# A change to a kernel

A Trainium2 kernel in raw Bass. Each change is traced through the code before it is run; then its result is given, and at the end why.

## The inputs

From the reference program:

~~~python
D_MODEL = 1024
BATCH = 1
SEQ = 512
DEPTH = 1
CHUNK = 64
EPS = 1e-6
N_BRANCH = 2
CONV_DIM = D_MODEL
CONV_WIDTH = 3
SSM_EXPAND = 2
D_SSM = SSM_EXPAND * D_MODEL
SSM_HEAD_DIM = 64
SSM_HEADS = D_SSM // SSM_HEAD_DIM
SSM_GROUPS = 8
SSM_STATE = 128
SSM_CONV_WIDTH = 4
SSM_CONV_DIM = D_SSM + 2 * SSM_GROUPS * SSM_STATE
DT_MIN = 1e-3
DT_MAX = 1e-1
D_FF = 4 * D_MODEL
N_MOD = 6
GRID_W = 64
CTX_LEN = 256
N_MIXERS = 3
D_FF_2 = 4 * D_MODEL
N_DIRS = 2
GLA_HEADS = 4
GLA_DK = D_MODEL // 2
GLA_DV = D_MODEL
GLA_HK = GLA_DK // GLA_HEADS
GLA_HV = GLA_DV // GLA_HEADS
GLA_IN = 2 * GLA_DK + 2 * GLA_DV
GLA_GATE_RANK = 16
GLA_TAU = 16.0
GLA_CHUNK = 64
MLSTM_HEADS = 4
MLSTM_INNER = 2 * D_MODEL
MLSTM_HD = MLSTM_INNER // MLSTM_HEADS
MLSTM_QKV_BLOCK = 4
MLSTM_N_BLOCKS = MLSTM_INNER // MLSTM_QKV_BLOCK
MLSTM_CONV = 4
MLSTM_CHUNK = 64
POOL_WINDOWS = (2, 4, 8, 16)
POOL_GROUP = D_MODEL // len(POOL_WINDOWS)
_drawn_inputs = setup_inputs
def setup_inputs(seed=0):
    out = dict(first_inputs(seed))
    for name, value in second_inputs(seed + 1).items():
        if name != "x":
            out[name + "_2"] = value
    return out
def setup_inputs(seed=0):
    import zlib
    import numpy as np
    out = dict(_drawn_inputs(seed))
    spreads = {}
    factors = {'ssm_conv_b': 8.0,
     'd_skip': 6.867,
     'ssm_norm_w': 3.193,
     'c_ctx_2': 3.812,
     'ada_b_2': 3.274,
     'norm1_g_2': 6.783,
     'norm2_g_2': 19.283,
     'gla_b_a_2': 5.661,
     'gla_g_head_2': 8.0,
     'final_g_2': 7.805}
    for name, (base, spread) in spreads.items():
        noise = np.random.default_rng([zlib.crc32(name.encode()), seed]).standard_normal(out[name].shape)
        drawn = base * np.exp(spread * noise) if base else spread * noise
        out[name] = jnp.asarray(drawn.astype(out[name].dtype))
    for name, factor in factors.items():
        out[name] = (out[name] * factor).astype(out[name].dtype)
    return out
~~~

## The kernel

This version passes the check below. Parts that the changes do not touch are left out, as marked.

~~~python
import concourse.bass as bass
from concourse import mybir
from contextlib import ExitStack
P = 128
D = 1024
T = 512
TC = 256
TA = T + TC
KT = D // P
SSM_GROUPS = 8
HEADS = 32
CH = 128
NCH = T // CH
# ... lines 14 to 87 left out
CCOL, _at = {}, 0
for _n, _w in CONSTS:
    CCOL[_n] = _at
    _at += _w
NCON = _at
# ... lines 93 to 98 left out
def build(nc, xT, ctxT, units, w_dt, w_a1, w_a2, ada1, ada2, params, consts, gconsts, outT):
    f32, f32r, i32 = mybir.dt.float32, mybir.dt.float32r, mybir.dt.int32
    ALU, ACT = mybir.AluOpType, mybir.ActivationFunctionType
    scratch = nc.dram_tensor("decay_rows", (2, HEADS, T), f32, kind="Internal").ap()
    ctx = ExitStack()
    with ctx:
# ... lines 105 to 109 left out
            def take(self, name, shape, dt=f32):
                n = 4
                for s in shape[1:]:
                    n *= s
                t = nc.alloc_sbuf_tensor_at(name, shape, dt, offset=self.at)
                self.at += (n + 31) // 32 * 32
                assert self.at <= self.end, (name, self.at, self.end)
                return t
        def sem(name):
            return ctx.enter_context(nc.semaphore(name))
        keep = Region(base, 7648)
        par = keep.take("par", [P, NPAR])
        con = keep.take("con", [P, NCON])
# ... lines 123 to 137 left out
        RV = ureg.end
# ... lines 139 to 144 left out
        RT = mreg.end
        WORK = end - RT
# ... lines 147 to 157 left out
        sr = Region(RT, WORK)
        pads = sr.take("pads", [P, 2, T + 3])
        bc = sr.take("bc", [P, 2, 2, T])
        xs = sr.take("xs", [P, 2, T])
        YS, ES = sr.at, sr.at + 8192 + 4096
        ys = sr.take("ys", [P, 2, 2, T])
        zs = sr.take("zs", [P, 2, T])
        es = sr.take("es", [P, NCH, 4, CH])
        eac = sr.take("eac", [P, 2, T])
# ... lines 167 to 173 stand in the diff
        slabs = [nc.alloc_sbuf_tensor_at(f"slab{i}", [P, 2 * D], f32, offset=at) for i, at in
                 enumerate([RU + 8192 * i for i in range(4)] + [RV + 40960 + 8192 * i for i in range(3)] + [YS])]
        macc = nc.alloc_sbuf_tensor_at("macc", [P, 2 * D], f32, offset=ES)
        xdt = v14.take("xdt", [P, 2, 256])
        xend = v14.take("xend", [P, 2, 256])
        v14l = Region(RV + 32768 + 14 * 2048, 4096)
# ... lines 180 to 185 stand in the diff
        aring = cr.take("aring", [P, ARING, 512])
        CT = cr.at
        ccx = cr.take("ccx", [P, T + 2])
        ccs = cr.take("ccs", [P, T])
        ct = cr.take("ct", [P, T])
        cy = cr.take("cy", [P, T])
# ... lines 192 to 229 left out
        wa1 = early.take("wa1", [P, KT * P])
        csq = early.take("csq", [P, 2, TC])
        cacc = early.take("cacc", [P, TC])
        crs = early.take("crs", [P, TC])
        psum = [ctx.enter_context(nc.psum_tensor(f"bank{i}", [P, T], f32)) for i in range(8)]
# ... lines 235 to 241 stand in the diff
        epsilons = con[:, CCOL["epsilons"]:CCOL["epsilons"] + 128]
        def pc(name, j=0):
            return par[:, PCOL[name] + j:PCOL[name] + j + 1]
        def pcd(name, j):
            return par[:, bass.ds(PCOL[name] + j, 1)]
        sgs = Region(RV + 8 * 2048, 16384).take("sgs", [P, KT, T])
        w_loaded = [sem(f"w_loaded{i}") for i in range(RAW)]
        w_hi = sem("w_hi")
        w_split = sem("w_split")
        unit_done = sem("unit_done")
        bank_free = [sem(f"bank_free{i}") for i in range(4)]
        in_ld = sem("in_ld"); slab_ld = [sem(f"slab_ld{i}") for i in range(8)]
        x_ld = sem("x_ld")
# ... lines 255 to 275 left out
        def hi_part(act, at, quads):
            act.wait_ge(w_loaded[at % RAW], (quads * 2 + at // RAW + 1) * 16)
            wait(act, unit_done, quads * 4 + at - AHEAD)
            act.activation(whi[:, at % SLOTS, :], wraw[:, at % RAW, :], ACT.Copy).then_inc(w_hi, 1)
# ... lines 280 to 285 left out
        def lo_part(dve, at, quads):
            dve.wait_ge(w_hi, quads * 4 + at + 1)
            dve.tensor_tensor(wlo[:, at % SLOTS, :], wraw[:, at % RAW, :],
                              whi[:, at % SLOTS, :].bitcast(f32), ALU.subtract).then_inc(w_split, 1)
# ... lines 290 to 292 left out
        def split_products(pe, out, hi, lo, rhs_hi, rhs_lo, first, last, tiles_ready=None):
            for k in range(KT):
# ... lines 295 to 299 left out
                mm = pe.matmul(out, wl, rhs_hi(k), start=False, stop=last and k == KT - 1)
            return mm
        def pe_unit(pe, ph, it, k, rhs_hi, rhs_lo, out_i=None, first=True, last=True, tiles_ready=None):
# ... lines 303 to 333 left out
        norm_sem = {s: sem(f"norm_{s}") for s in ("sq", "added", "summed", "rs", "t", "hi", "u")}
        class Norm:
# ... lines 336 to 354 left out
            def root(self, act, mean):
# ... lines 356 to 358 left out
                act.activation(self.rs[:, :n], self.rs[:, :n], ACT.Exp, scale=-0.5).then_inc(norm_sem["rs"], 1)
            def modulate(self, act):
                for j in range(KT if self.hi is not None else 0):
# ... lines 362 to 364 left out
                    for dst in (self.hi(j), nsq[:, j % 2, :self.n]):
                        last = act.activation(dst, nt[:, j % 2, :self.n], ACT.Identity, scale=self.gain(j),
                                              bias=self.shift(j))
                    last.then_inc(norm_sem["hi"], 1)
# ... lines 369 to 384 left out
            def dve(self, dve, rs_ready=None, gain=None):
# ... lines 386 to 401 left out
                for j in range(KT):
                    dve.wait_ge(norm_sem["hi"], self.mods + j + 1)
                    dve.tensor_tensor(self.lo(j), nsq[:, j % 2, :n], self.hi(j).bitcast(f32),
                                      ALU.subtract).then_inc(norm_sem["u"], 1)
# ... lines 406 to 408 left out
        def double_square(act, f, j):
            act.wait_ge(norm_sem["added"], f.adds + j * 2)
            act.activation(nsq[:, 0, :], f.x(j), ACT.Square).then_inc(norm_sem["sq"], 1)
            act.activation(nsq[:, 1, :], f.x(j), ACT.Square, scale=f.gain(j)).then_inc(norm_sem["sq"], 1)
        def double_act(act, f, g):
            act.wait_ge(norm_sem["summed"], f.one + 2)
            act.activation(g.rs[:], g.bank[:], ACT.Ln, scale=1.0 / D, bias=eps_squared)
            act.drain()
            act.activation(g.rs[:], g.rs[:], ACT.Exp, scale=-0.5).then_inc(norm_sem["rs"], 1)
            g.modulate(act)
            act.activation(f.rs[:], f.bank[:], ACT.Ln, scale=1.0 / D, bias=eps)
            act.drain()
            act.activation(f.rs[:], f.rs[:], ACT.Exp, scale=-0.5).then_inc(norm_sem["rs"], 1)
        def double_pool(pool, f, j):
            for i in range(2):
# ... lines 424 to 426 left out
                else:
                    pool.tensor_tensor(nt[:, i, :], nt[:, i, :], nsq[:, i, :], ALU.add).then_inc(norm_sem["added"], 1)
# ... lines 429 to 436 left out
            pe.wait_ge(norm_sem["sq"], f.all + 2 * KT)
            sums(1, lambda i: nsq[:, i, :], False).then_inc(norm_sem["summed"], 2)
        def u_h(k):
            return uhi[:, k, :]
        def u_l(k):
# ... lines 442 to 448 stand in the diff
                wait(pe, S["b_dve"], 4 * g)
            b = psum[4 + c % 2]
            wait(pe, S["m_rdy"], 4 * g + c - 1)
            s = slice(c * CH, (c + 1) * CH)
            pe.matmul(b[:, 384:512], bc[:, par_, 0, s], bc[:, par_, 1, s], start=True, stop=True)
            for q in range(2):
                pe.transpose(b[:, q * 128:(q + 1) * 128], xs[:, q, s], ident)
            pe.transpose(b[:, 256:384], bc[:, par_, 0, s], ident).then_inc(S["pe_a"], 1)
        def pe_b(pe, g, par_, c):
            pe.wait_ge(S["m_rdy"], 4 * g + c + 1)
            wait(pe, S["b_dve"], 4 * g + c)
            if c == 0:
                wait(pe, S["f_ln"], g)
            s = slice(c * CH, (c + 1) * CH)
            for h in range(4):
                mm = pe.matmul(psum[6][(h % 2) * 64:(h % 2) * 64 + 64, (h // 2) * CH:(h // 2 + 1) * CH],
                               xdt[:, c % 2, h * 64:(h + 1) * 64], es[:, c, h, :], start=True, stop=True)
            if c > 0:
                for q in range(2):
                    mm = pe.matmul(psum[6][:, 256 + q * CH:256 + (q + 1) * CH], st[:, q * 128:(q + 1) * 128],
                                   bc[:, par_, 1, s], start=True, stop=True)
            if c < NCH - 1:
                mm = pe.matmul(psum[7][:, 0:256], bT[:, c % 2, :], xend[:, c % 2, :], start=True, stop=True)
            mm.then_inc(S["pe_b"], 1)
        def pe_n(pe, g):
            pe.wait_ge(S["f_add"], g + 1)
            pe.wait_ge(S["b_dve"], 4 * g + 4)
            pe.matmul(psum[6][:], ones, sqs[:, 0, :], start=True, stop=True).then_inc(S["f_pe"], 1)
        def pe_slot(pe, k, g, par_, prev):
            q = 1 - par_
            if prev and k == 0:
                pe_b(pe, g - 1, q, 0)
                pe_a(pe, g - 1, q, 2)
            if prev and k == 1:
                pe_b(pe, g - 1, q, 1)
                pe_a(pe, g - 1, q, 3)
            if prev and k in (2, 3):
                pe_b(pe, g - 1, q, k)
            if prev and k == 5:
                pe_n(pe, g - 1)
            if k in (4, 5) and not tail(g):
                pe_a(pe, g, par_, k - 4)
        def tail(g):
            return isinstance(g, int) and g == SSM_GROUPS
        def act_conv(act, g, par_, k, it, ph, ku):
            wait_unit(act, ph, it, ku)
            dst = conv_dst(par_, k)
            if k >= 2:
                wait(act, S["pe_a"], 4 * g)
                wait(act, S["y_skip"], g)
            wait(act, S["cv_d"], 4 * g + k - 1)
            ps = bank(ph, ku)
            act.activation(dst, ps[:], ACT.Identity, scale=pcd("ssm_w", 96 + 4 * g + k),
                           bias=pcd("ssm_b", 4 * g + k))
            act.activation(pads[:, k % 2, 3:], ps[:], ACT.Copy).then_inc(S["cv_a"], 1)
            act.drain().then_inc(freed(ph, ku), 1)
        def conv_dst(par_, k):
            return bc[:, par_, k, :] if k < 2 else xs[:, k - 2, :]
# ... lines 507 to 519 stand in the diff
                wait_unit(act, ph, it, ku)
                wait(act, S["f_y"], g)
                act.activation(zs[:, k - 4, :], bank(ph, ku)[:], ACT.Silu).then_inc(S["z_s"], 1)
                act.drain().then_inc(freed(ph, ku), 1)
# ... lines 524 to 537 stand in the diff
            dve.wait_ge(S["cv_a"], 4 * g + k + 1)
            dst = conv_dst(par_, k)
            for tap in range(3):
                last = dve.scalar_tensor_tensor(dst, pads[:, k % 2, tap:tap + T], pcd("ssm_w", 32 * tap + 4 * g + k),
                                                dst, ALU.mult, ALU.add)
                if tap < 2:
                    dve.drain()
            last.then_inc(S["cv_d"], 1)
        def per_head(t, c, g):
            return t[:, c, bass.ds(4 * g, 4)].unsqueeze(2).to_broadcast([P, 4, 64])
        def dve_a(dve, g, c):
            dve.wait_ge(S["pe_a"], 4 * g + c + 1)
            wait(dve, S["pe_b"], 4 * g + c - 1)
            b = psum[4 + c % 2]
            x4 = b[:, 0:256].rearrange("p (h f) -> p h f", h=4)
            dve.tensor_tensor(xdt[:, c % 2, :].rearrange("p (h f) -> p h f", h=4), x4, per_head(dtT, c, g), ALU.mult)
            if c < NCH - 1:
# ... lines 555 to 563 stand in the diff
            s = slice(c * CH, (c + 1) * CH)
            y = ys[:, par_, :, s]
            if c > 0:
                dve.wait_ge(S["eac_ld"], 64 * g + 64)
                dve.tensor_tensor(ty[:], psum[6][:, 256:512].rearrange("p (q t) -> p q t", q=2), eac[:, :, s], ALU.mult)
                dve.drain()
                dve.tensor_tensor(y, y, ty[:], ALU.add)
                dve.drain()
            dve.tensor_tensor(y, y, psum[6][:, 0:256].rearrange("p (q t) -> p q t", q=2), ALU.add)
            if c == 0:
                dve.tensor_copy(st[:], psum[7][:, 0:256])
            elif c < NCH - 1:
                s4 = st[:].rearrange("p (h f) -> p h f", h=4)
                dve.tensor_tensor(s4, s4, per_head(decT, c, g), ALU.mult)
                dve.drain()
                dve.tensor_tensor(st[:], st[:], psum[7][:, 0:256], ALU.add)
            dve.drain().then_inc(S["b_dve"], 1)
        def dve_slot(dve, k, g, par_, prev, here):
            if prev:
                q = 1 - par_
# ... lines 584 to 590 left out
                if k == 4:
                    dve_b(dve, g - 1, q, 3)
                    dve.wait_ge(S["z_s"], 2 * g)
                    dve.tensor_tensor(ys[:, q, :, :], ys[:, q, :, :], zs[:], ALU.mult).then_inc(S["f_y"], 1)
            if here and k < 4:
                dve_taps(dve, g, par_, k)
            if k == 5:
                if here:
                    dve.wait_ge(S["cv_s"], 4 * g + 4)
                    for q in range(2):
                        last = dve.tensor_scalar(ys[:, par_, q, :], xs[:, q, :], pcd("d_skip", 2 * g + q), None, ALU.mult)
                    last.then_inc(S["y_skip"], 1)
                    dve.drain()
                    dve_a(dve, g, 0)
                if prev:
                    q_ = 1 - par_
                    dve.wait_ge(S["f_rs"], g)
# ... lines 608 to 610 left out
                    dve.drain().then_inc(S["f_n"], 1)
                if prev:
                    at = bass.ds(2 * g - 2, 2)
                    dve.wait_ge(S["f_hi"], g)
                    dve.tensor_tensor(vlo[:, at, :], ys[:, q_, :, :], vhi[:, at, :].bitcast(f32),
                                      ALU.subtract).then_inc(S["f_fin"], 1)
                    dve.drain()
        def pool_squares(pool, g):
            pool.wait_ge(S["f_sq"], g)
            pool.tensor_tensor(sqs[:, 0, :], sqs[:, 0, :], sqs[:, 1, :], ALU.add).then_inc(S["f_add"], 1)
        def pool_group(pool, g):
            def load(c):
                wait(pool, S["pe_b"], 4 * g - 4 + c + 1)
# ... lines 624 to 645 stand in the diff
                    pool.dma_start(eac[64 * hh:64 * hh + 64, q, :],
                                   scratch[1, bass.ds(4 * g + 2 * q + hh, 1), :].rearrange("a t -> (a t)").partition_broadcast(64)
                                   ).then_inc(S["eac_ld"], 16)
            if not (isinstance(g, int) and g == 0):
                pool_squares(pool, g)
        def x_tile(j):
            return xr[:, bass.ds(j, 1), :].rearrange("p a t -> p (a t)")
# ... lines 653 to 655 left out
        N2 = {n: sem(n) for n in ("x2_ld", "cc_a", "cc_x", "cc_y", "cc_h", "cc_l", "cg_a", "co_d", "mh", "ml", "wo_d", "ada_ld0", "ada_ld1", "ada_ld2", "ada_ld3", "ada_used", "ada_read", "ada_mod", "r_h", "r_l", "dn_d", "out_st")}
# ... lines 657 to 661 left out
        G = {n: sem(n) for n in ("xc_ld", "gcon_ld", "c_sq", "c_add", "c_sum", "c_rs", "c_u", "uc_h", "uc_l",
# ... lines 663 to 673 left out
        def ada_load(pool, laps, src, col0, ks, steps):
            def step(it):
                for n, k in enumerate(ks):
                    wait(pool, N2["ada_used"], it * len(ks) + (laps - 1) * ARING + n + 1)
                    pool.dma_start(aring[:, n % ARING, :], src[k * P:(k + 1) * P, bass.ds(it * 512 + col0, 512)]
                                   ).then_inc(N2[f"ada_ld{n % ARING}"], 16)
            run(pool, steps, step, peel_first=laps == 0)
        def ada_piece(dve, laps, it, ks, n, accs):
            k, per = ks[n], len(ks) // ARING
            dve.wait_ge(N2[f"ada_ld{n % ARING}"], it * (16 * per) + (laps + n // ARING + 1) * 16)
            for ccol, acc0 in accs:
                acc = aacc[:, bass.ds(it * 512 + acc0, 512)]
                w, c = aring[:, n % ARING, :], c_act[:, ccol + k:ccol + k + 1]
                if k == 0:
                    last = dve.tensor_scalar(acc, w, c, None, ALU.mult)
                else:
                    last = dve.scalar_tensor_tensor(acc, w, c, acc, ALU.mult, ALU.add)
            last.then_inc(N2["ada_used"], 1)
# ... lines 692 to 698 left out
        def ada_dve(dve, n, parts):
            dve.wait_ge(N2["ada_read"], n)
            for dst, src, count, bias in parts:
                dve.tensor_tensor(mod[:, dst:dst + count], psum[7][:, 256 + src:256 + src + count],
                                  par[:, bias:bias + count], ALU.add)
# ... lines 704 to 717 left out
        def mlp_up_dve(dve, ph, done, beside=lambda it, k: None):
            def step(it):
                for k in range(4):
# ... lines 721 to 723 left out
                    dve.tensor_tensor(vlo[:, at, :].rearrange("p a t -> p (a t)"), hq[:, k % 2, :],
                                      vhi[:, at, :].rearrange("p a t -> p (a t)").bitcast(f32),
                                      ALU.subtract).then_inc(N2["r_l"], 1)
# ... lines 727 to 758 left out
        def out_hi(act, ph, square, before=lambda: None):
# ... lines 760 to 845 left out
        def values_act(act, h, pair):
# ... lines 847 to 851 left out
            act.activation(vt[:, h % 2, 2 * pair:2 * pair + 2, :], gla_bank(use)[:].rearrange("p (i v) -> p i v", i=2),
                           ACT.Copy).then_inc(G["v_a"], 1)
# ... lines 854 to 860 left out
        def keys_ctx_act(act, h):
            act.wait_ge(unit_done, GLA0 + k_at(h) + 1)
            act.activation(kf[:, :TC], gla_bank(k_use(h) + 1)[:, :TC], ACT.Copy).then_inc(G["k_a"], 1)
            act.drain().then_inc(gla_freed(k_use(h) + 1), 1)
        def queries_act(act, h):
            act.wait_ge(unit_done, GLA0 + q_at(h) + 1)
            wait(act, G["zl"], 2 * h)
            act.activation(qf[:], gla_bank(q_use(h))[:], ACT.Copy, scale=float(P) ** -0.5).then_inc(G["q_a"], 1)
# ... lines 869 to 883 left out
        def gate_act(act, h, d):
            bias = pc("b_a", h + 4 * d)
# ... lines 886 to 894 left out
            act.activation(ez[d][:], ez[d][:], ACT.Ln, bias=1.0).then_inc(G["za"], 1)
# ... lines 896 to 912 left out
        def decay_act(act, h, d):
            act.wait_ge(G["zb"], 2 * h + d + 1)
            act.activation(gld[:, h % 2, d, :], glb[:, d, :], ACT.Exp, scale=1.0 / TAU)
            act.activation(ez[d][:], ez[d][:], ACT.Exp, scale=-1.0 / TAU).then_inc(G["ex"], 1)
            act.activation(ki[h % 2][:, d, :], zz[d][:, TC:], ACT.Exp, scale=-1.0 / TAU)
            act.activation(qd[h % 2][:, d, :], zz[d][:, TC:], ACT.Exp, scale=1.0 / TAU).then_inc(G["exq"], 1)
# ... lines 919 to 968 left out
        def att_dve(dve, h, p):
# ... lines 970 to 980 left out
            dve.tensor_tensor(atts[:, p, :], am[:, 0, :], am[:, 1, :], ALU.add).then_inc(G["att_d"], 1)
# ... lines 982 to 1016 left out
        def states_dve(dve, h, i):
            dve.wait_ge(G["st_p"], 6 * h + i + 1)
            for d in range(2):
# ... lines 1020 to 1023 left out
                else:
                    dve.scalar_tensor_tensor(gst[:, d, :], gst[:, d, :], gld[:, h % 2, d, 12 + r:13 + r], new,
                                             ALU.mult, ALU.add).then_inc(G["st_d"], 1)
# ... lines 1027 to 1038 left out
        def out_root_act(act, h):
# ... lines 1040 to 1043 left out
            act.activation(ors[:], ors[:], ACT.Exp, scale=-0.5).then_inc(G["o_rs"], 1)
# ... lines 1045 to 1055 left out
        def out_hi_act(act, h):
            act.wait_ge(G["r_m"], 2 * h + 2)
            dst = ohl[h][0][:] if h < 3 else uhi[:, 0:2, :]
            act.activation(dst, og[h % 3][:], ACT.Copy).then_inc(G["o_hi"], 1)
# ... lines 1060 to 1077 left out
        def down1b_act(act, square):
            for u in range(16):
# ... lines 1080 to 1089 left out
                if u == 11:
                    act.wait_ge(G["wa1_ld"], 16)
                    act.activation(wa1h[:], wa1[:], ACT.Copy).then_inc(G["wa1_h"], 1)
                if u == 14:
# ... lines 1094 to 1097 left out
                    act.activation(crs[:], crs[:], ACT.Exp, scale=-0.5).then_inc(G["c_rs"], 1)
            for j in (6, 7):
                square(j, 0)
        def down1b_dve(dve, b2):
            for u in range(16):
# ... lines 1103 to 1111 left out
                if u == 12:
                    dve.wait_ge(G["wa1_h"], 1)
                    dve.tensor_tensor(wa1l[:], wa1[:], wa1h[:].bitcast(f32), ALU.subtract).then_inc(G["wa1_l"], 1)
# ... lines 1115 to 1223 left out
        def gla_start_act(act):
            act.wait_ge(G["c_u"], KT)
            act.activation(uch[:], xc[:], ACT.Copy).then_inc(G["uc_h"], 1)
# ... lines 1227 to 1300 left out
        def gla_start_dve(dve):
            lo_part(dve, GLA0 + 3, 0)
            dve.wait_ge(G["uc_h"], 1)
            dve.tensor_tensor(ucl[:], xc[:], uch[:].bitcast(f32), ALU.subtract).then_inc(G["uc_l"], 1)
# ... lines 1305 to 1382 left out
        def _(sp):
            sp.dma_start(par[:], params).then_inc(in_ld, 16)
            sp.dma_start(con[:], consts).then_inc(in_ld, 16)
# ... lines 1386 to 1390 left out
            sp.dma_start(dw[:], w_dt).then_inc(S["dw_ld"], 16)
# ... lines 1392 to 1410 left out
        def _(pool):
            pool.memset(pads[:, :, 0:3], 0.0).then_inc(S["pad0"], 1)
            norm_a.pool(pool)
            pool.wait_ge(S["scr_st"], 32)
            pool.wait_ge(S["dt_done"], 1)
# ... lines 1416 to 1419 left out
            pool.wait_ge(S["f_fin"], SSM_GROUPS)
# ... lines 1421 to 1433 left out
            def gates(h):
                wait(pool, G["z_d"], h * 2)
                for d in range(2):
                    pool.dma_start(wa2c[32 * d:32 * d + 16, :], w_a2[d, :, bass.ds(h * P, P)]).then_inc(G["wa2_ld"], 16)
            gates(0)
            def context_sum(j):
# ... lines 1440 to 1442 left out
                else:
                    pool.tensor_tensor(cacc[:], cacc[:], csq[:, j % 2, :], ALU.add).then_inc(G["c_add"], 1)
# ... lines 1445 to 1460 left out
        def _(act):
            act.wait_ge(in_ld, 32)
            act.activation(c_act[:], par[:, PCOL["c"]:PCOL["c"] + 24], ACT.Silu).then_inc(S["cact"], 1)
            def before_modulation():
                act.wait_ge(S["dw_ld"], 16)
                act.activation(dwh[:], dw[:], ACT.Copy).then_inc(S["dw_hi"], 1)
                act.activation(nega[:], pc("a_log"), ACT.Exp).then_inc(S["dt_nega"], 1)
# ... lines 1468 to 1472 left out
            act.wait_ge(S["dt_ps"], 1)
            act.activation(dx[:], psum[4][:], ACT.Identity, bias=pc("dt_bias"))
# ... lines 1475 to 1477 left out
            act.activation(de[:], de[:], ACT.Exp, scale=-1.0).then_inc(S["dt_e"], 1)
            act.wait_ge(S["dt_w"], 1)
            act.activation(dl[:], dd[:], ACT.Ln).then_inc(S["dt_ln"], 1)
            act.wait_ge(S["dt_ac"], 1)
            act.dma_start(scratch[0], dac[0:HEADS, :]).then_inc(S["scr_st"], 16)
            act.activation(dea[:], dac[:], ACT.Exp).then_inc(S["dt_ea"], 1)
            act.wait_ge(S["dt_ea"], 1)
            act.dma_start(scratch[1], dea[0:HEADS, :]).then_inc(S["scr_st"], 16)
# ... lines 1486 to 1498 stand in the diff
                for k in range(6):
                    split_hi(act, ph, it, k0 + k)
                    act_slot(act, k, g, par_, prev, it, ph, k0 + k, True)
            def ssm2(it):
                ssm(it, "ssm", 0, it * 2 + 1, 1, True)
# ... lines 1504 to 1514 left out
            act.wait_ge(S["f_fin"], SSM_GROUPS)
            act.dma_start(xr[:], xT.rearrange("(k p) t -> p k t", p=P)).then_inc(N2["x2_ld"], 16)
            only_hi(act, "ssm_out")
            def conv(it):
                for k in range(4):
                    split_hi(act, "conv", it, k)
                    wait_unit(act, "conv", it, k)
                    if k == 0:
                        wait(act, N2["cc_x"], it)
                        act.activation(ccs[:], bank("conv", 0)[:], ACT.Copy).then_inc(N2["cc_a"], 1)
                        act.drain().then_inc(freed("conv", 0), 1)
                    if k == 3:
                        at = bass.ds(it, 1)
# ... lines 1528 to 1530 left out
                        act.activation(vhi[:, at, :].rearrange("p a t -> p (a t)"), cy[:], ACT.Copy).then_inc(N2["cc_h"], 1)
# ... lines 1532 to 1535 left out
            def conv_out(it):
                for k in range(4):
                    split_hi(act, "conv_out", it, k)
                    act.wait_ge(N2["co_d"], it * 4 + k + 1)
                    act.activation(uhi[:, bass.ds(it * 4 + k, 1), :], mg[:, bass.ds(it * 4 + k, 1), :],
                                   ACT.Copy).then_inc(N2["mh"], 1)
# ... lines 1542 to 1557 left out
            norm_m.act(act, first=KT)
            mlp_up_act(act, "up2a", 32)
            only_hi(act, "down2a")
            mlp_up_act(act, "up2b", 48)
            out_hi(act, "down2b", ready_square(norm_f2, N2["dn_d"], 8))
            norm_f2.act(act, first=KT)
# ... lines 1564 to 1569 stand in the diff
                if k == 0:
                    dve.tensor_scalar(macc[:], slabs[k][:], c_act[:, k:k + 1], None, ALU.mult)
                else:
                    last = dve.scalar_tensor_tensor(macc[:], slabs[k][:], c_act[:, k:k + 1], macc[:], ALU.mult, ALU.add)
                if k < KT - 1:
                    dve.drain()
            last.then_inc(S["mod_acc"], 1)
            dve.wait_ge(S["dw_hi"], 1)
            dve.tensor_tensor(dwl[:], dw[:], dwh[:].bitcast(f32), ALU.subtract).then_inc(S["dw_lo"], 1)
            dve.wait_ge(S["mod_ps"], 1)
            dve.tensor_tensor(mod[:, 0:16], psum[7][:, 256:272], par[:, PCOL["b_ada"]:PCOL["b_ada"] + 16], ALU.add)
            dve.drain()
            dve.scalar_tensor_tensor(g1s[:, 0:8], mod[:, 8:16], 1.0, par[:, PCOL["ln1"]:PCOL["ln1"] + 8],
                                     ALU.add, ALU.mult)
# ... lines 1584 to 1588 left out
            dve.wait_ge(S["dt_e"], 1)
            dve.tensor_scalar(dd[:], de[:], 1.0, None, ALU.add).then_inc(S["dt_w"], 1)
            dve.drain()
            dve.reciprocal(dr[:], dd[:])
            dve.tensor_scalar(dac[:], dd[:], -1.0, None, ALU.add)
            dve.drain()
            dve.tensor_tensor(de[:], de[:], dac[:], ALU.subtract)
            dve.drain()
            dve.tensor_tensor(de[:], de[:], dr[:], ALU.mult)
            dve.wait_ge(S["dt_ln"], 1)
            dve.drain()
            dve.tensor_tensor(de[:], de[:], dl[:], ALU.add)
            dve.drain()
            dve.scalar_tensor_tensor(dd[:], dx[:], 0.0, de[:], ALU.max, ALU.add)
            dve.wait_ge(S["dt_nega"], 1)
            dve.drain()
            dve.tensor_scalar(dr[:], dd[:], nega[:], -1.0, ALU.mult, ALU.mult)
# ... lines 1606 to 1612 stand in the diff
            dve.drain()
            dve.wait_ge(S["pad0"], 1)
            def ssm(it, ph, k0, g, par_, prev):
                for k in range(6):
                    split_lo(dve, ph, it, k0 + k)
                    dve_slot(dve, k, g, par_, prev, True)
# ... lines 1619 to 1630 left out
            def ssm_out(it):
                for k in range(4):
                    split_lo(dve, "ssm_out", it, k)
                    if k % 2:
                        m = mg[:, bass.ds(it * 2 + k // 2, 1), :].rearrange("p a t -> p (a t)")
# ... lines 1636 to 1640 left out
            def conv(it):
                for k in range(4):
# ... lines 1643 to 1645 left out
                    if k == 1:
# ... lines 1647 to 1652 left out
                        for tap in range(2):
                            dve.scalar_tensor_tensor(ct[:], ccx[:, tap:tap + T], pcd("conv_w", it + 8 * tap), ct[:],
                                                     ALU.mult, ALU.add)
# ... lines 1656 to 1661 left out
                    if k == 3:
                        at = bass.ds(it, 1)
                        dve.wait_ge(N2["cc_h"], it + 1)
                        dve.tensor_tensor(vlo[:, at, :].rearrange("p a t -> p (a t)"), cy[:],
                                          vhi[:, at, :].rearrange("p a t -> p (a t)").bitcast(f32),
                                          ALU.subtract).then_inc(N2["cc_l"], 1)
# ... lines 1668 to 1672 left out
            def conv_out(it):
                for k in range(4):
                    at = bass.ds(it * 4 + k, 1)
# ... lines 1676 to 1680 left out
                    dve.tensor_tensor(m, m, ct[:], ALU.add).then_inc(N2["co_d"], 1)
                    dve.drain()
                    dve.wait_ge(N2["mh"], it * 4 + k + 1)
                    dve.tensor_tensor(ulo[:, at, :].rearrange("p a t -> p (a t)"), m,
                                      uhi[:, at, :].rearrange("p a t -> p (a t)").bitcast(f32),
                                      ALU.subtract).then_inc(N2["ml"], 1)
# ... lines 1687 to 1690 left out
            dve.scalar_tensor_tensor(g1s[:, 8:16], mod[:, 32:40], 1.0, par[:, PCOL["ln2"]:PCOL["ln2"] + 8],
                                     ALU.add, ALU.mult)
            dve.wait_ge(N2["x2_ld"], 16)
            dve.drain()
            def w_o(it):
                for k in range(4):
                    at = bass.ds(it * 4 + k, 1)
# ... lines 1698 to 1700 left out
                    dve.scalar_tensor_tensor(x, bank("w_o", k)[:], mod[:, bass.ds(it * 4 + 16 + k, 1)], x,
                                             ALU.mult, ALU.add).then_inc(N2["wo_d"], 1)
# ... lines 1703 to 1720 left out
            def gla_o(it):
                for k in range(4):
                    x = xr[:, bass.ds(it * 4 + k, 1), :].rearrange("p a t -> p (a t)")
                    split_lo(dve, "gla_o", it, k)
                    wait_unit(dve, "gla_o", it, k)
                    dve.scalar_tensor_tensor(x, bank("gla_o", k)[:], mod[:, bass.ds(it * 4 + 64 + k, 1)], x,
                                             ALU.mult, ALU.add).then_inc(G["go_d"], 1)
# ... lines 1728 to 1736 left out
        def _(pe):
            pe.wait_ge(in_ld, 32)
            norm_a.pe(pe)
            pe.wait_ge(S["mod_acc"], 1)
            for j in range(16):
                mm = pe.matmul(psum[7][:, 256 + j:257 + j], macc[:, j * P:(j + 1) * P], ones[:, 0:1], start=True, stop=True)
            mm.then_inc(S["mod_ps"], 1)
            pe.wait_ge(S["dw_lo"], 1)
            pe_first_units(pe, "ssm0", norm_a.ready, 1, (psum[4], dwh, dwl, S["dt_ps"]))
            def ssm(it, ph, k0, g, par_, prev):
                for k in range(6):
                    if prev or k > 0:
                        pe_unit(pe, ph, it, k0 + k, u_h, u_l)
                    if not prev and k == 1:
                        pe.wait_ge(S["dt_ac"], 1)
                        for a, src in ((0, dd), (1, dac)):
                            for c in range(NCH):
                                mm = pe.transpose(psum[5][:, a * 128 + c * 32:a * 128 + c * 32 + 32],
                                                  src[0:HEADS, c * CH:(c + 1) * CH], ident[0:HEADS, 0:HEADS])
# ... lines 1756 to 1762 stand in the diff
                    pe_slot(pe, k, g, par_, prev)
            def ssm2(it):
                ssm(it, "ssm", 0, it * 2 + 1, 1, True)
                ssm(it, "ssm", 6, it * 2 + 2, 0, True)
            ssm(0, "ssm0", 0, 0, 0, False)
# ... lines 1768 to 1773 left out
            pe.wait_ge(S["f_fin"], SSM_GROUPS)
            def ssm_out(it):
                for k in range(4):
                    half = k % 2
                    pe_unit(pe, "ssm_out", it, k, lambda t: v_h(t + 8 * half), lambda t: v_l(t + 8 * half),
                            out_i=k // 2, first=half == 0, last=half == 1)
# ... lines 1780 to 1838 left out
def packed_params(i):
# ... lines 1840 to 1844 left out
    bias = np.asarray(i["ssm_conv_b"][0])
# ... lines 1846 to 1862 left out
def constants():
# ... lines 1864 to 1866 left out
    last = np.zeros((P, P), f)
    last[P - 1] = 1.0
    con = [np.eye(P, dtype=f), np.ones((P, P), f), last, np.where(t >= s, 0.0, -1e30).astype(f),
# ... lines 1870 to 1875 left out
    return np.concatenate(con, axis=1), np.concatenate(gcon, axis=1)
def kernel(**inputs):
# ... lines 1878 to 1886 left out
    con, gcon = constants()
# ... lines 1888 to 1907 left out
~~~

## The check

Each version is built for the chip and then run in the instruction-level simulator with its race detector on. The run must end, and the outputs must be finite and agree with the reference within bounds. A version can fail by a data race, a semaphore race, a deadlock, NaN or inf, wrong values, a read of memory that it has not written, or a refusal by the build. The simulator fills memory that was never written with NaN and refuses most reads of bytes that still belong to an earlier tile. The race detector takes semaphore waits and drains, with what follows from them, as order. Queue order serves between TensorE's matmuls and transposes, except in the row-tile case below; on another engine it does not order a compute instruction's write after an earlier compute instruction's read, whatever the distance. It also counts as data races, when nothing orders them, two engines on one PSUM bank and 32-partition quadrant, reads included; two matmuls from different row tiles of one tiling mode into one bank and quadrant; and two Pool instructions in which different Q7 cores both read or both write the same 16 partitions, the cores being counted from each operand's start partition. A wait on an engine's compute instruction covers its earlier compute instructions. Most reads of SBUF or PSUM bytes last written under another tensor's name are refused, padding included.

## Change 1, to the kernel above

~~~diff
--- before.py
+++ after.py
@@ -167,7 +167,7 @@
         sqs = sr.take("sqs", [P, 2, T])
         srs = sr.take("srs", [P, T])
         dtT = sr.take("dtT", [P, NCH, HEADS])
-        acT = sr.take("acT", [P, NCH, HEADS])
+        nacT = sr.take("nacT", [P, NCH, HEADS])
         endT = sr.take("endT", [P, NCH, HEADS])
         decT = sr.take("decT", [P, NCH, HEADS])
         v14 = Region(RV + 14 * 2048, 4096)
@@ -180,6 +180,7 @@
         bT = v14l.take("bT", [P, 2, CH])
         st = v14l.take("st", [P, 256])
         ty = v14l.take("ty", [P, 2, CH])
+        msc = v14l.take("msc", [P, 2, CH])
         cr = Region(RT, WORK)
         xr = cr.take("xr", [P, KT, T])
         aacc = cr.take("aacc", [P, 4096])
@@ -235,7 +236,7 @@
         ident = con[:, CCOL["ident"]:CCOL["ident"] + 128]
         ones = con[:, CCOL["ones"]:CCOL["ones"] + 128]
         last_row = con[:, CCOL["last_row"]:CCOL["last_row"] + 128]
-        causal_add = con[:, CCOL["causal_add"]:CCOL["causal_add"] + 128]
+        causal = con[:, CCOL["causal_add"]:CCOL["causal_add"] + 128]
         resets = con[:, CCOL["resets"]:CCOL["resets"] + 512]
         eps = con[:, CCOL["eps"]:CCOL["eps"] + 1]
         eps_squared = con[:, CCOL["eps_squared"]:CCOL["eps_squared"] + 1]
@@ -442,7 +443,7 @@
             return ulo[:, k, :]
         norm_a = Norm(0, 0, lambda j: x0[:, j, :], T, lambda j: g1s[:, j:j + 1], lambda j: mod[:, j:j + 1],
                       u_h, u_l, psum[6])
-        S = {n: sem(n) for n in ("cact", "mod_ps", "mod_acc", "dw_ld", "dw_hi", "dw_lo", "dt_ps", "dt_e", "dt_w", "dt_ln", "dt_ac", "dt_ea", "scr_st", "dt_tp", "dt_tok", "dt_last", "dt_lastd", "dt_done", "dt_nega", "pad0", "cv_a", "cv_d", "cv_s", "y_skip", "z_s", "e_ld0", "e_ld1", "e_ld2", "e_ld3", "e_seg", "e_exp", "eac_ld", "pe_a", "dt_dec", "m_rdy", "pe_b", "b_dve", "f_y", "f_sq", "f_add", "f_pe", "f_ln", "f_rs", "f_n", "f_hi", "f_fin")}
+        S = {n: sem(n) for n in ("cact", "mod_ps", "mod_acc", "dw_ld", "dw_hi", "dw_lo", "dt_ps", "dt_e", "dt_w", "dt_ln", "dt_ac", "dt_ea", "scr_st", "dt_tp", "dt_tok", "dt_last", "dt_lastd", "dt_done", "dt_nega", "pad0", "cv_a", "cv_d", "cv_s", "y_skip", "z_s", "e_ld0", "e_ld1", "e_ld2", "e_ld3", "e_exp", "causal", "eac_ld", "pe_a", "dt_dec", "m_rdy", "pe_b", "b_dve", "f_y", "f_sq", "f_add", "f_pe", "f_ln", "f_rs", "f_n", "f_hi", "f_fin")}
         def pe_a(pe, g, par_, c):
             pe.wait_ge(S["cv_s"], 4 * g + 4)
             if c == 0:
@@ -507,13 +508,14 @@
         def act_silu(act, g, par_, k):
             act.wait_ge(S["cv_d"], 4 * g + k + 1)
             act.activation(conv_dst(par_, k), conv_dst(par_, k), ACT.Silu).then_inc(S["cv_s"], 1)
+        def act_exponentials(act, g, c):
+            act.wait_ge(S[f"e_ld{c}"], 16 * g + 16)
+            for h in range(4):
+                last = act.activation(es[:, c, h, :], es[:, c, h, :], ACT.Exp, bias=nacT[:, c, bass.ds(4 * g + h, 1)])
+            last.then_inc(S["e_exp"], 1)
         def act_slot(act, k, g, par_, prev, it, ph, ku, here):
-            if 1 <= k <= 3 and here:
+            if 1 <= k <= 4 and here:
                 act_silu(act, g, par_, k - 1)
-            if k == 4 and here:
-                act_silu(act, g, par_, 3)
-                act.wait_ge(S["e_seg"], 4 * g + NCH - 1)
-                act.activation(es[:, :NCH - 1], es[:, :NCH - 1], ACT.Exp).then_inc(S["e_exp"], 1)
             if here and k < 4:
                 act_conv(act, g, par_, k, it, ph, ku)
             if here and k >= 4:
@@ -524,14 +526,20 @@
             if k == 4 and prev:
                 act.wait_ge(S["f_y"], g)
                 act.activation(sqs[:], ys[:, 1 - par_, :, :], ACT.Square).then_inc(S["f_sq"], 1)
+            if k == 5:
+                act.preload_act_table_set("natural_log_exp_and_others")
             if k == 5 and here:
-                act.wait_ge(S["e_seg"], 4 * g + NCH)
-                act.activation(es[:, NCH - 1], es[:, NCH - 1], ACT.Exp).then_inc(S["e_exp"], 1)
+                act_exponentials(act, g, 0)
+                act_exponentials(act, g, 1)
             if k == 5 and prev:
                 act.wait_ge(S["f_pe"], g)
                 act.activation(srs[:], psum[6][:], ACT.Ln, scale=1.0 / 256, bias=eps)
                 act.drain().then_inc(S["f_ln"], 1)
                 act.activation(srs[:], srs[:], ACT.Exp, scale=-0.5).then_inc(S["f_rs"], 1)
+            if k == 5 and here:
+                act_exponentials(act, g, 2)
+                act_exponentials(act, g, 3)
+            if k == 5 and prev:
                 act.wait_ge(S["f_n"], g)
                 act.activation(vhi[:, bass.ds(2 * g - 2, 2), :], ys[:, 1 - par_, :, :], ACT.Copy).then_inc(S["f_hi"], 1)
         def dve_taps(dve, g, par_, k):
@@ -555,9 +563,11 @@
                 dve.tensor_tensor(xend[:, c % 2, :].rearrange("p (h f) -> p h f", h=4), x4, per_head(endT, c, g),
                                   ALU.mult)
                 dve.tensor_copy(bT[:, c % 2, :], b[:, 256:384])
-            dve.wait_ge(S["e_exp"], 2 * g + (2 if c == NCH - 1 else 1))
-            dve.tensor_tensor(es[:, c, :, :], es[:, c, :, :],
-                              b[:, 384:512].unsqueeze(1).to_broadcast([P, 4, CH]), ALU.mult)
+            dve.tensor_tensor(msc[:, c % 2, :], b[:, 384:512], causal, ALU.mult)
+            dve.wait_ge(S["e_exp"], 4 * g + c + 1)
+            dve.drain()
+            dve.scalar_tensor_tensor(es[:, c, :, :], es[:, c, :, :], 1.0,
+                                     msc[:, c % 2, :].unsqueeze(1).to_broadcast([P, 4, CH]), ALU.min, ALU.mult)
             dve.drain().then_inc(S["m_rdy"], 1)
         def dve_b(dve, g, par_, c):
             dve.wait_ge(S["pe_b"], 4 * g + c + 1)
@@ -624,22 +634,8 @@
                 pool.dma_start(es[:, c, :, :],
                                scratch[0, bass.ds(4 * g, 4), c * CH:(c + 1) * CH].partition_broadcast(P)
                                ).then_inc(S[f"e_ld{c}"], 16)
-            def exponents(c):
-                pool.wait_ge(S[f"e_ld{c}"], 16 * g + 16)
-                pool.tensor_tensor(es[:, c, :, :], es[:, c, :, :],
-                                   causal_add.unsqueeze(1).to_broadcast([P, 4, CH]), ALU.add)
-                pool.drain()
-                pool.tensor_tensor(es[:, c, :, :], es[:, c, :, :],
-                                   acT[:, c, bass.ds(4 * g, 4)].unsqueeze(2).to_broadcast([P, 4, CH]),
-                                   ALU.subtract).then_inc(S["e_seg"], 1)
-            load(0)
-            load(1)
-            exponents(0)
-            load(2)
-            exponents(1)
-            load(3)
-            exponents(2)
-            exponents(3)
+            for c in range(NCH):
+                load(c)
             wait(pool, S["b_dve"], 4 * g)
             for hh in range(2):
                 for q in range(2):
@@ -1486,13 +1482,13 @@
             act.wait_ge(S["dt_tp"], 1)
             tp = psum[5][:].rearrange("p (a c h) -> p a c h", a=4, c=NCH)
             act.activation(dtT[:], tp[:, 0, :, :], ACT.Copy)
-            act.activation(acT[:], tp[:, 1, :, :], ACT.Copy)
+            act.activation(nacT[:], tp[:, 1, :, :], ACT.Copy, scale=-1.0)
             act.drain().then_inc(S["dt_tok"], 1)
             act.wait_ge(S["dt_last"], 1)
-            act.activation(decT[:], psum[4][:, 0:128].rearrange("p (c h) -> p c h", c=NCH), ACT.Exp
-                           ).then_inc(S["dt_dec"], 1)
+            act.activation(decT[:], psum[4][:, 0:128].rearrange("p (c h) -> p c h", c=NCH), ACT.Exp,
+                           scale=-1.0).then_inc(S["dt_dec"], 1)
             act.wait_ge(S["dt_lastd"], 1)
-            act.activation(endT[:], endT[:], ACT.Exp)
+            act.activation(endT[:], endT[:], ACT.Exp, scale=-1.0)
             act.drain().then_inc(S["dt_lastd"], 1)
             act.wait_ge(S["pad0"], 1)
             def ssm(it, ph, k0, g, par_, prev):
@@ -1564,6 +1560,7 @@
         @block.vector
         def _(dve):
             dve.wait_ge(in_ld, 32)
+            dve.tensor_scalar(causal, causal, -0.5, None, ALU.is_ge)
             dve.wait_ge(S["cact"], 1)
             for k in range(KT):
                 dve.wait_ge(slab_ld[k], 16)
@@ -1606,7 +1603,7 @@
             dve.drain()
             dve.tensor_tensor_scan(dac[:], resets, dr[:], 0.0, ALU.mult, ALU.add).then_inc(S["dt_ac"], 1)
             dve.wait_ge(S["dt_dec"], 1)
-            dve.tensor_tensor(endT[:], psum[4][:, 0:128].rearrange("p (c h) -> p c h", c=NCH), acT[:],
+            dve.tensor_tensor(endT[:], psum[4][:, 0:128].rearrange("p (c h) -> p c h", c=NCH), nacT[:],
                               ALU.subtract).then_inc(S["dt_lastd"], 1)
             dve.wait_ge(S["dt_lastd"], 2)
             dve.tensor_tensor(endT[:], endT[:], dtT[:], ALU.mult).then_inc(S["dt_done"], 1)
@@ -1756,7 +1753,7 @@
                         mm.then_inc(S["dt_tp"], 1)
                     if not prev and k == 2:
                         pe.wait_ge(S["dt_tok"], 1)
-                        pe.matmul(psum[4][:, 0:128], last_row, acT[:].rearrange("p c h -> p (c h)"),
+                        pe.matmul(psum[4][:, 0:128], last_row, nacT[:].rearrange("p c h -> p (c h)"),
                                   start=True, stop=True).then_inc(S["dt_last"], 1)
                     if not prev and k == 4:
                         pe.wait_ge(S["dt_done"], 1)
~~~

### Trace

1. Hunks in order.
- `acT` becomes `nacT`, with the same shape and offset.
- `msc` [P,2,CH] is added to region `v14l`.
- The constant slice `causal_add` is renamed `causal`.
- `e_seg` leaves the semaphore list and `causal` enters it.
- `act_exponentials` is added. `act_slot` loses its two bulk Exp calls and gains four per-chunk calls at k == 5, with a table preload before them.
- `dve_a` writes `msc` from bank 4 + c%2, waits for `e_exp` at 4g+c+1, then does min and mult into `es`.
- Pool loses `exponents` and keeps its loads.
- The start of the kernel uses scale=-1.0 on `nacT`, `decT` and `endT`. `endT` subtracts `nacT`, and PE's last-row product reads `nacT`.
- DVE turns `causal` into a 0/1 mask in place.

2. Space. `v14l = Region(RV + 32768 + 14 * 2048, 4096)`. `bT` is 2·128·4 = 1024 bytes, `st` 1024, `ty` 1024 and `msc` 1024. The sum is 4096, and `assert self.at <= self.end` holds with equality. `nacT` keeps `acT`'s size.

3. Who else owns `msc`'s bytes? They are RV+64512 to RV+65536. Slab 6 at RV+57344 covers 8192 bytes, so it ends there too. DVE reads slab 6 in the modulation loop with a drain after it for k = 6, long before the first `dve_a`, and the slab's DMA was waited on by `slab_ld`. The offset also matches slots 14 and 15 of `vlo` if `vlo` starts at RV+32768; that allocation is left out. Those slots would be written with `at = bass.ds(2 * g - 2, 2)` at g = 8, on DVE, after `dve_a(7, 3)` ended in `dve.drain().then_inc(S["m_rdy"], 1)`. `msc` is written under its own name before each read.

4. `msc` on DVE. The write `dve.tensor_tensor(msc[:, c % 2, :], b[:, 384:512], causal, ALU.mult)` has one PSUM and one SBUF input, which the Trainium skill's PSUM page allows (at most one tensor input from PSUM). A `dve.drain()` stands before the read. Slot 0 is written at c = 0 and again at c = 2, with the first call's closing drain between. Bank order: `pe_a` for chunk c waits for `m_rdy` at 4g+c-1, which is the end of `dve_a` for chunk c-2, the last user of that bank. The new PSUM read lies before that increment and after the `pe_a` wait.

5. The mask. `np.where(t >= s, 0.0, -1e30)` compared with `ALU.is_ge` -0.5 gives 1.0 or 0.0. The write follows `dve.wait_ge(in_ld, 32)`, which covers both printed loads. Does another engine read these columns? Pool's read in `exponents` is deleted; PE's `ident`, `ones` and `last_row` are other columns. DVE's own later reads come after the modulation loop's drains.

6. Signs. `dr` is dd·nega·-1, so `dac` falls along a chunk. `nacT` is -ac. The exponent is dac[t] + nacT[s] = ac[t] - ac[s], as before. `last_row` times `nacT` gives -ac_last, and Exp with scale -1.0 gives exp(ac_last) for `decT`. `endT` is -ac_last + ac[s], and scale -1.0 gives exp(ac_last - ac[s]). All three agree with the old values.

7. Is the bias ready and legal? `bias=nacT[:, c, bass.ds(4 * g + h, 1)]` is a [P,1] operand, which ScalarE accepts as a per-partition pointer. `nacT` is written on ACT and followed by `act.drain().then_inc(S["dt_tok"], 1)`. A dynamic start of the same form already serves in `pcd`. DVE's read of `nacT` comes after `dt_dec`, PE's after `dt_tok`.

8. Semaphore counts. `e_exp` rises once per chunk, four per group. At g = 0 the waits are 1, 2, 3, 4; at g = 3 they are 13 to 16; at g = 7 they are 29 to 32. Only ACT increments it, in the order c = 0, 1, 2, 3. The last activation carries the increment, which covers the three heads before it. `e_ld{c}` reaches 16g+16, and its next load waits for `pe_b` at 4(g+1)-4+c+1 = 4g+c+1. That needs `m_rdy`, hence `e_exp`, hence ACT's own wait on `e_ld{c}`. No increment can arrive ahead of its wait.

9. Does removing `e_seg` drop an order? ACT rewrites `bc[:, par_]` at group g while `pe_b` of group g-2 read it. In group g-1, ACT waits for `e_ld3`, whose load waited for `pe_b` at 4(g-1), the end of group g-2. That order remains. `pool.wait_ge(S["scr_st"], 32)` still precedes the row loads. `eac` still waits for `b_dve` at 4g.

10. Can slot 5 deadlock? ACT does exponentials 0 and 1, which need loads that follow `pe_b` at slots 0 and 1. It then waits for `f_pe`: PE's `pe_n` needs `f_add`, which needs Pool's square after its loads, all of which need only `pe_b(g-1, 0..3)` and `b_dve` at 4g from slot 4. DVE's `dve_a(g, 0)` needs `pe_a` from PE slot 4 and `e_exp` 4g+1. DVE then waits for `f_rs`, which ACT gives before exponentials 2 and 3. ACT's `f_n` wait comes last, and DVE supplies it after `f_rs`. The later `dve_a` calls lie partly in omitted lines; chunk 1's value is given before ACT waits on DVE's `f_n`. At g = 8, `here` is false, and neither exponentials nor `dve_a(8, 0)` run. No cycle appears.

11. Does the unmasked Exp break the values? For t < s the exponent ac[t] - ac[s] is positive. With dt near `DT_MAX` 0.1 and a decay rate of 16, 127 steps sum to about 203, above fp32's limit near 88.7, so `es` may hold inf. DVE then takes min with 1.0, giving 1.0, and multiplies by a finite score times 0. No inf·0 product forms: the mask is in `msc`, and the min is first. For t >= s the exponent is at most 0, and the min changes nothing. The inf stays inside `es` until overwritten, and PE reads only the clamped result. The stated check names finite outputs; whether an inf on the way alone fails is not settled by the code, and `a_log` is not shown.

12. Operand rules. `scalar_tensor_tensor` has two SBUF inputs, both starting at partition 0, so the quadrant hang rule is not met. Copy with a scale already stands in `queries_act`. `preload_act_table_set` comes after the Silu; the set named has exp and ln by the Trainium skill's ScalarE page. Whether the builder has that call is not shown in the printed lines. The semaphore `causal` is unused, which costs only a slot.

13. Weighing. No certain fault is found. The first risk is the transient inf in `es`; the second is the preload call. The riskiest new access is the read of `es` after Exp without a mask, closed by `1.0, msc[...], ALU.min, ALU.mult`. The forecast is a pass.

Verdict before the run: it passes the check (chance of passing: 70 in 100).

### Result

The version produced NaN or inf.

~~~text
NonfiniteError: dt.float32@es_85_set+256:[[2048, 128], [1, 128]]_acted has 3695 nonfinite elements, 22.552490234375%
~~~

## Trying a fix

Step 11 found it. Offset 256 with 128 columns is chunk 0, head 2 of `es`, just after Exp; 3695 of 16384 elements (22.55%) overflowed. `ALU.min` comes too late, so the exponent must be clamped first. Relu with `scale=-1.0` does that on ACT, given positive `acT`.

~~~diff
--- before.py
+++ after.py
@@ -168,5 +168,5 @@
         srs = sr.take("srs", [P, T])
         dtT = sr.take("dtT", [P, NCH, HEADS])
-        nacT = sr.take("nacT", [P, NCH, HEADS])
+        acT = sr.take("acT", [P, NCH, HEADS])
         endT = sr.take("endT", [P, NCH, HEADS])
         decT = sr.take("decT", [P, NCH, HEADS])
@@ -512,6 +512,8 @@
             act.wait_ge(S[f"e_ld{c}"], 16 * g + 16)
             for h in range(4):
-                last = act.activation(es[:, c, h, :], es[:, c, h, :], ACT.Exp, bias=nacT[:, c, bass.ds(4 * g + h, 1)])
-            last.then_inc(S["e_exp"], 1)
+                act.activation(es[:, c, h, :], es[:, c, h, :], ACT.Relu, scale=-1.0,
+                               bias=acT[:, c, bass.ds(4 * g + h, 1)])
+            act.drain()
+            act.activation(es[:, c, :, :], es[:, c, :, :], ACT.Exp, scale=-1.0).then_inc(S["e_exp"], 1)
         def act_slot(act, k, g, par_, prev, it, ph, ku, here):
             if 1 <= k <= 4 and here:
@@ -1483,11 +1485,11 @@
             tp = psum[5][:].rearrange("p (a c h) -> p a c h", a=4, c=NCH)
             act.activation(dtT[:], tp[:, 0, :, :], ACT.Copy)
-            act.activation(nacT[:], tp[:, 1, :, :], ACT.Copy, scale=-1.0)
+            act.activation(acT[:], tp[:, 1, :, :], ACT.Copy)
             act.drain().then_inc(S["dt_tok"], 1)
             act.wait_ge(S["dt_last"], 1)
-            act.activation(decT[:], psum[4][:, 0:128].rearrange("p (c h) -> p c h", c=NCH), ACT.Exp,
-                           scale=-1.0).then_inc(S["dt_dec"], 1)
+            act.activation(decT[:], psum[4][:, 0:128].rearrange("p (c h) -> p c h", c=NCH), ACT.Exp
+                           ).then_inc(S["dt_dec"], 1)
             act.wait_ge(S["dt_lastd"], 1)
-            act.activation(endT[:], endT[:], ACT.Exp, scale=-1.0)
+            act.activation(endT[:], endT[:], ACT.Exp)
             act.drain().then_inc(S["dt_lastd"], 1)
             act.wait_ge(S["pad0"], 1)
@@ -1604,5 +1606,5 @@
             dve.tensor_tensor_scan(dac[:], resets, dr[:], 0.0, ALU.mult, ALU.add).then_inc(S["dt_ac"], 1)
             dve.wait_ge(S["dt_dec"], 1)
-            dve.tensor_tensor(endT[:], psum[4][:, 0:128].rearrange("p (c h) -> p c h", c=NCH), nacT[:],
+            dve.tensor_tensor(endT[:], psum[4][:, 0:128].rearrange("p (c h) -> p c h", c=NCH), acT[:],
                               ALU.subtract).then_inc(S["dt_lastd"], 1)
             dve.wait_ge(S["dt_lastd"], 2)
@@ -1754,5 +1756,5 @@
                     if not prev and k == 2:
                         pe.wait_ge(S["dt_tok"], 1)
-                        pe.matmul(psum[4][:, 0:128], last_row, nacT[:].rearrange("p c h -> p (c h)"),
+                        pe.matmul(psum[4][:, 0:128], last_row, acT[:].rearrange("p c h -> p (c h)"),
                                   start=True, stop=True).then_inc(S["dt_last"], 1)
                     if not prev and k == 4:
~~~

Relu gives max(ac[s] - ac[t], 0), so Exp with scale -1.0 sees nothing above 0 and yields at most 1. The mask in `msc` still zeroes t < s, and t >= s keeps its value. The drain orders Exp after Relu; `e_exp` still rises four times per group, and no space is added. The signs of `decT` and `endT` return to the passing version's. A hidden race or deadlock in slot 5 remains the main risk. Chance of passing: 80 in 100.

The patched version passed the check.

The run confirms that clamping before Exp removes the overflow; the patched version was not run on a chip. The patch cures it, giving up the one-pass biased Exp and the change's negated copy for a Relu pass and a drain. No run tested the sign hunks alone. "given positive `acT`" holds only in the sense of not negated: `acT` holds ac itself, whose values are not positive. `ALU.min` with 1.0 and the semaphore `causal` are idle and could go.

## Why change 1 failed

An Exp must be bounded at its own input when its result is checked there; a later min or mask comes too late. Before the change, `exponents` added `causal_add`, -1e30 for t < s, ahead of the Exp, so no masked pair had a positive exponent. By the code's arithmetic, min(inf, 1.0) is 1.0 and the mask makes it 0, so a chip would likely give right values; this was not run.

The trace in hindsight. Step 11 reached the place and computed the size (127 steps at 1.6, about 203), then set it aside with "The stated check names finite outputs; whether an inf on the way alone fails is not settled by the code". The printed check also lists "NaN or inf" among the failures without limiting it to the outputs, and the run shows that an inf in `es` was enough, whatever DVE did next. Step 13 then ranked it as the first risk but forecast a pass.

Step 3 was loose: `msc`, at RV+64512 to RV+65536, lies in slot 15 alone, since slot 14 ends at RV+63488. Step 12's open question on `preload_act_table_set` is answered by the first run, which built and reached the Exp; the patched version keeps that call.

To carry over. When a mask or clamp moves from before an Exp to after it, compute the largest exponent among the entries to be masked; here the check refuses an inf at the activation itself, even where a later min would remove it.
